# A change to a kernel

A Trainium2 kernel in raw Bass. Each change is traced through the code before it is run; then its result is given, and at the end why.

## The inputs

From the reference program:

~~~python
D_MODEL = 1024
BATCH = 1
SEQ = 256
DEPTH = 1
GLA_HEADS = 4
GLA_DK = 64
GLA_DV = 128
GLA_RANK = 16
GLA_TAU = 16.0
GLA_CHUNK = 64
MOBA_HEADS = 8
MOBA_HD = 64
MOBA_BLOCK = 256
MOBA_TOPK = 3
MOBA_QCHUNK = 64
ROPE_THETA = 10000.0
MIX_WIDTH = GLA_HEADS * GLA_DV + MOBA_HEADS * MOBA_HD
IN_SPLITS = (GLA_HEADS * GLA_DK, GLA_HEADS * GLA_DK, GLA_HEADS * GLA_DV, GLA_HEADS * GLA_DV,
             GLA_RANK, MOBA_HEADS * MOBA_HD, MOBA_HEADS * MOBA_HD, MOBA_HEADS * MOBA_HD)
IN_WIDTH = sum(IN_SPLITS)
PEER_HEADS = 8
PEER_NKEYS = 128
PEER_N = PEER_NKEYS * PEER_NKEYS
PEER_QDIM = 256
PEER_TOPK = 16
PEER_TOKCHUNK = 128
EPS = 1e-6
DEPTH_2 = 2
PLE_DIM = 256
BLOCK = 128
SB_HEADS = 8
SB_DIM = 64
SB_WIDTH = SB_HEADS * SB_DIM
HG_HEADS = 4
HG_DK = 128
HG_DV = 128
HG_QK = HG_HEADS * HG_DK
HG_V = HG_HEADS * HG_DV
HG_CHUNK = 64
AB_SPLITS = [SB_WIDTH] * 3 + [HG_QK] * 2 + [HG_V] * 2
AB_IN = sum(AB_SPLITS)
AB_OUT = SB_WIDTH + HG_V
SW_HEADS = 16
SW_KV_HEADS = 4
def setup_inputs(seed=0):
    out = dict(first_inputs(seed))
    for name, value in second_inputs(seed + 1).items():
        if name != "x":
            out[name + "_2"] = value
    return out
def setup_inputs(seed=0):
    import zlib
    import numpy as np
    out = dict(_drawn_inputs(seed))
    spreads = {}
    factors = {'gla_b_alpha': 2.838,
     'gla_out_norm_w': 4.944,
     'moba_q_norm_w': 8.0,
     'moba_k_norm_w': 8.0,
     'mix_scale': 5.554,
     'norm2_w': 25.589,
     'mix_norm_2': 3.925,
     'hg_out_norm_2': 7.07,
     'q_norm_2': 8.0,
     'k_norm_2': 8.0,
     'sinks_2': 64.0,
     'ffn_norm_2': 3.456,
     'ffn_conv_b_2': 3.612,
     'ple_norm_2': 64.0,
     'rel_bias_2': 4.992}
    for name, (base, spread) in spreads.items():
        noise = np.random.default_rng([zlib.crc32(name.encode()), seed]).standard_normal(out[name].shape)
        drawn = base * np.exp(spread * noise) if base else spread * noise
        out[name] = __import__('jax').numpy.asarray(drawn.astype(out[name].dtype))
    for name, factor in factors.items():
        out[name] = (out[name] * factor).astype(out[name].dtype)
    return out
~~~

## The kernel

This version passes the check below. Parts that the changes do not touch are left out, as marked.

~~~python
from contextlib import ExitStack
import numpy as np
import concourse.bass as bass
from concourse import mybir
F32 = mybir.dt.float32
F32R = mybir.dt.float32r
U32 = mybir.dt.uint32
ALU = mybir.AluOpType
ACT = mybir.ActivationFunctionType
AX = mybir.AxisListType.X
P = 128
D = 1024
S = 256
TT = S // P
KC = D // P
# ... lines 16 to 19 left out
PH, NKEYS, TOPK = 8, 128, 16
UNITS = TT * PH
# ... lines 22 to 25 left out
BANK = 512
# ... lines 27 to 53 left out
def tile_job(name, n, t):
    if name == "win":
        if n in (1, 5):
            return (J[f"win_{n}"], J[f"win_{n}b"])[t]
        return t + (J["win"] if n == 0 else J["win_2"] if n == 2 else J["win_3"] + 2 * (n - 3))
    if name in ("wout", "about", "cout"):
        return J[name + "_last"] if n == t == 1 else J[name] + 2 * t + n
    if name == "ab":
        return J[f"ab_{n}b"] if t and f"ab_{n}b" in J else J[f"ab_{n}"] + t
    if name.startswith("gate"):
        return (J[name + "_first"], J[name + "_mid"], J[name], J[name] + 1)[2 * t + n]
    if n == 2:
        return J["c_2b"] if t else J["c_2"]
    return J[name + "_first"] if n == t == 0 else J[name] + 2 * n + t - 1
# ... lines 68 to 71 left out
def shape_constants():
# ... lines 73 to 75 left out
    cols, at = [], {}
# ... lines 77 to 115 left out
def build(nc, a, out, at):
    ctx = ExitStack()
    with ctx:
        sems = {}
        def sem(name):
            if name not in sems:
                sems[name] = ctx.enter_context(nc.semaphore(name))
            return sems[name]
        def sb(name, shape, dt=F32):
            return ctx.enter_context(nc.sbuf_tensor(name, shape, dt))
        SLOT, HALF = 4096, 2048
        O_RAW, O_HI, O_LO, O_SCR, O_XN, O_X, O_T, O_PROJ, O_A, O_B, O_END = np.cumsum(
# ... lines 128 to 130 left out
        def place(name, shape, col, dt=F32):
            return nc.alloc_sbuf_tensor_at(name, shape, dt, offset=base + 4 * col)
        RAW = place("weights_raw", [P, 2 * SLOT], O_RAW)
        WHI = place("weights_hi", [P, 2 * SLOT], O_HI, F32R)
        WLO = place("weights_lo", [P, 2 * SLOT], O_LO, F32R)
        ROWS = place("expert_rows", [P, 6 * SLOT], O_RAW)
        SCR = place("scratch", [P, 4096], O_SCR)
        XN = place("x_norm", [P, TT, D], O_XN)
        X = place("x_res", [P, TT, D], O_X)
# ... lines 140 to 145 left out
        PROJ = place("proj", [P, 7168], O_PROJ)
        HHI = place("hidden_hi", [P, FT, S], O_PROJ, F32R)
        HLO = place("hidden_lo", [P, FT, S], O_SCR, F32R)
        PROJ_RAW = place("ple_proj_raw", [P, HALF], O_SCR + 2048)
        PROJ_HI = place("ple_proj_hi", [P, HALF], O_PROJ, F32R)
        PROJ_LO = place("ple_proj_lo", [P, HALF], O_PROJ + 2048, F32R)
        A = place("work_a", [P, 4096], O_A)
# ... lines 153 to 155 left out
        C = sb("consts", [P, sum(n for _, n in at.values())])
# ... lines 157 to 163 left out
        PS = ctx.enter_context(nc.psum_tensor("ps", [P, 8, BANK], F32))
# ... lines 165 to 169 left out
        zeros = causal_add[:, 0:P]
        NORM_COL = {0: 0, 1: 64, 2: 8, 3: 24, 4: 40, 5: 16, 6: 32, 7: 48}
        MIX_COL = {0: 56, 1: None, 2: None}
        LATE = (0, 2, 4, 5, 7)
# ... lines 174 to 188 left out
        def window_weights(u, b, n=1):
            o = b % 8 * P
            cols = proj_c[:, b // 8, o:o + n * P] if u % 2 else A[:, 2048 + o:2048 + o + n * P]
# ... lines 192 to 223 left out
        N2W = PROJ[:, 4096:5120]
# ... lines 225 to 251 left out
        XP = PS[:, XP_BANK:XP_BANK + 2, :]
# ... lines 253 to 257 left out
        SP_BANKS = [L0[:, m // 2, (m % 2) * BANK:(m % 2 + 1) * BANK] for m in range(4)] + [
            SCR[:, m * BANK:(m + 1) * BANK] for m in range(2)]
# ... lines 260 to 272 left out
        CT = A[:, 0:2048].rearrange("p (q n) -> p q n", q=4)
        UP_SUM = A[:, 2048:4096].rearrange("p (q n) -> p q n", q=4)
        GATE = A[:, 2048:4096].rearrange("p (t n) -> p t n", t=TT)
        PIN = B[:, 0:1024].rearrange("p (l t n) -> p l t n", l=2, t=TT)
# ... lines 277 to 285 stand in the diff
        def cols512(m, c0, n=512):
            return m[:, c0:c0 + n].rearrange("(c p) n -> p c n", p=P)
        w_in, ab_in, c_in = a["w_in"][0], a["ab_w_in_2"][0], a["c_w_in_2"][0]
        up_w, down_w = a["ffn_up_2"], a["ffn_down_2"]
# ... lines 290 to 292 left out
        AB_ORDER = [0, 1, 4, 3, 2, 5, 6]
        C_ORDER = [2, 0, 1]
        RING = 4
# ... lines 296 to 298 left out
        def chunk(name, n, slots, m, c0):
            return [(name, 2 * n + h, slots[h], m[h * BANK:(h + 1) * BANK, c0:c0 + BANK].rearrange("(c p) n -> p c n", p=P))
                    for h in range(2)]
        def ffn_and_ple(l):
# ... lines 303 to 306 left out
            at = off + FT + FP
            gate = [x for n in range(2)
                    for x in chunk(f"gate{l}", n, [(at + 2 * n + h) % RING for h in range(2)], a["ple_gate_2"][l], 512 * n)]
            return up + down + gate + [(f"proj{l}", 0, RING, a["ple_proj_2"][l].rearrange("(c p) n -> p c n", p=P))]
# ... lines 311 to 317 stand in the diff
        PIECES += [x for n in range(2) for x in chunk("cout", n, ((3, 0), (1, 2))[n], a["c_w_out_2"][0], 512 * n)]
        PIECES += ffn_and_ple(1)
        class Piece:
# ... lines 321 to 334 stand in the diff
            w.count, w.landed = uses[h], 16 * dmas[r]
            if name.startswith("down"):
                w.used = (sem("down_used"), (FP - 1) * int(name[-1]) + n + 1) if n < FP - 1 else (pe_done, END[name + "_1"])
            elif name.startswith("up"):
                w.used = (pe_done, J[name] + 2 * n + 2)
            elif name == "query":
                w.used = (pe_done, query_job(n) + 1)
            elif name.startswith("proj"):
                w.used = (pe_done, END[name + "_1"])
            else:
                w.used = (pe_done, tile_job(name, n // 2, 1) + 1)
            holder[h] = raw_holder[r] = (name, n)
            pieces[name, n] = w
        def part(t, c):
            return t[:, :].rearrange("p (c n) -> p c n", c=c)
        def up_parts(j0, q):
            b, o = (j0 + 2 * q) % 8, UP_SUM[:, q, :].rearrange("p (g t) -> p g t", g=2)
            if b < 7:
                return [(o, PS[:, b:b + 2, :])]
            return [(o[:, g:g + 1, :], PS[:, (b + g) % 8:(b + g) % 8 + 1, :]) for g in range(2)]
        def split_hi(eng, copy, name, n):
            w = pieces[name, n]
            eng.wait_ge(raw_loaded[w.r], w.landed)
            if w.before is not None:
                eng.wait_ge(*pieces[w.before].used)
            copy(w.hi[:, :], w.raw[:, :]).then_inc(hi_ready[w.h], 1)
        def split_lo(eng, name, n):
            w = pieces[name, n]
            eng.wait_ge(raw_loaded[w.r], w.landed)
            eng.wait_ge(hi_ready[w.h], w.count)
            eng.tensor_tensor(w.lo[:, :], w.raw[:, :], w.hi[:, :].bitcast(F32), ALU.subtract).then_inc(lo_ready[w.h], 1)
# ... lines 366 to 372 left out
        def _(sp):
            def free(name, n):
                b = pieces[name, n].raw_before
                if b is not None:
                    sp.wait_ge(hi_ready[pieces[b].h], pieces[b].count)
                    sp.wait_ge(lo_ready[pieces[b].h], pieces[b].count)
            def load(name, n):
                w = pieces[name, n]
                free(name, n)
                sp.dma_start(part(w.raw, w.src.shape[1]), w.src).then_inc(raw_loaded[w.r], 16)
            sp.dma_start(C[:, 0:P], a["c_small"][:, 0:P]).then_inc(sem("ident_loaded"), 16)
            for t in range(TT):
                sp.dma_start(X[:, t, :], a["x"][0, t * P:(t + 1) * P, :]).then_inc(sem(f"x_loaded{t}"), 16)
# ... lines 386 to 391 left out
            sp.dma_start(C[:, P:], a["c_small"][:, P:]).then_inc(sem("const_loaded"), 16)
# ... lines 393 to 406 left out
            for p in range(4, 12):
                load("win", p)
            for p in halves(0):
                load("wout", p)
# ... lines 411 to 414 left out
            for p in halves(1):
                load("wout", p)
            for n in range(4):
                load("query", n)
            sp.wait_ge(evac_done, END["mb_O1"])
            sp.dma_start(N2W, a["norm2_w"][0].partition_broadcast(P)).then_inc(sem("n2w_loaded"), 16)
            sp.dma_start(SKN, a["peer_subkeys"][0].rearrange("h q k d -> k (h q) d")).then_inc(sem("subkeys_loaded"), 16)
            load("query", 4)
            sp.wait_ge(pe_done, END["subk_rest"])
            load("query", 5)
# ... lines 425 to 435 stand in the diff
            for p in halves(0):
                load("about", p)
            sp.wait_ge(pe_done, END["hg_L5"])
            sp.wait_ge(sem("h_bexp"), 1)
            for p in halves(1):
                load("about", p)
            def ffn_loads(l):
                def load_up(h, col):
                    src = up_w[l].rearrange("(c p) (g n) -> p c g n", p=P, g=2)
                    dst = RAW[:, h * HALF:(h + 1) * HALF].rearrange("p (c g n) -> p c g n", c=KC, g=2)
                    for g in range(2):
                        sp.dma_start(dst[:, :, g, :], src[:, :, g, bass.ds(col, P)]).then_inc(raw_loaded[h], 16)
                def peeled(n):
                    free(f"up{l}", n)
                    load_up(pieces[f"up{l}", n].h, n * P)
                for n in range(RING):
                    peeled(n)
                with sp.Fori(1, UP_BODIES) as i:
                    for q in range(RING):
                        w = pieces[f"up{l}", q]
                        sp.wait_ge(hi_ready[w.h], i + (w.count - 1))
                        sp.wait_ge(lo_ready[w.h], i + (w.count - 1))
# ... lines 458 to 460 left out
                for n in range(FP):
                    load(f"down{l}", n)
# ... lines 463 to 482 left out
            for t in range(TT):
                sp.wait_ge(sem("ple_added"), 2 * TT + 2 * t + 2)
                sp.dma_start(out[0, t * P:(t + 1) * P, :], X[:, t, :]).then_inc(sem("out_written"), 16)
            sp.wait_ge(sem("out_written"), 16 * TT)
        @block.gpsimd
        def _(pool):
            def split(name, n):
                w = pieces[name, n]
                pool.wait_ge(raw_loaded[w.r], w.landed)
                pool.wait_ge(hi_ready[w.h], w.count)
                for c0 in range(0, HALF, BANK):
                    c = slice(c0, c0 + BANK)
                    ins = pool.tensor_tensor(w.lo[:, c], w.raw[:, c], w.hi[:, c].bitcast(F32), ALU.subtract)
                ins.then_inc(lo_ready[w.h], 1)
# ... lines 497 to 527 left out
            pool.tensor_tensor(XN[:, 0], XN[:, 0], N2W, ALU.mult).then_inc(sem("tokens_scaled"), 1)
# ... lines 529 to 537 left out
            def query_split(n):
                w = pieces["query", n]
                pool.wait_ge(hi_ready[w.h], w.count)
                pool.wait_ge(lo_ready[w.h], w.count)
            def first_pairs():
                pool.wait_ge(sem("idx_ready"), 1)
                for n in range(TOPK):
                    if n < 4:
                        query_split(n)
                    elif n == 4:
                        pool.wait_ge(*pieces["query", 0].used)
                    elif n in (6, 7, 8):
                        query_split((6, 7, 5)[n - 6])
                    elif n in (9, 11):
                        pool.wait_ge(*pieces["query", 6 if n == 9 else 7].used)
# ... lines 553 to 555 left out
            def pairs(u, q, blocks=4):
                hold("idx_ready", u + 1)
                for b in range(blocks):
                    hold("rows_summed", u * 4 + (b - 3))
# ... lines 560 to 563 left out
            with pool.Fori(1, UNITS // 2 - 1) as i:
                pairs(i * 2, 0)
                pairs(i * 2 + 1, 1)
            pairs(UNITS - 2, 0)
            pairs(UNITS - 1, 1, 3)
            pool.wait_ge(sem("rows_summed"), 4 * UNITS - 4)
            for n in range(12, 16):
# ... lines 571 to 580 stand in the diff
            pool.wait_ge(sem("h_silu"), 2)
            gated_gain(HG_GAIN, proj_ab[:, :, 3072:3584])
            for l in range(2):
                for n in range(2, RING):
                    split(f"up{l}", n)
                def hidden(i, tiles):
                    for q in range(tiles):
                        pool.wait_ge(sem("silu_done"), i * RING + (FT * l + q + 1))
                        g, u = CT[:, q, 0:S], CT[:, q, S:2 * S]
                        hi = HHI[:, :, :].rearrange("p c t -> p (c t)")[:, bass.ds(i * (RING * S) + q * S, S)]
                        lo = HLO[:, :, :].rearrange("p c t -> p (c t)")[:, bass.ds(i * (RING * S) + q * S, S)]
                        pool.tensor_tensor(hi, g, u, ALU.mult).then_inc(sem("hidden_hi_ready"), 1)
# ... lines 593 to 595 left out
                        pool.tensor_tensor(lo, g, hi.bitcast(F32), ALU.subtract).then_inc(sem("hidden_ready"), 1)
# ... lines 597 to 613 left out
        def _(act):
# ... lines 615 to 624 left out
            def x_hi(j, col=None, pairs=PAIRS, jobs=(0, 1, 2, 3)):
                for n in jobs:
                    m = pairs[n]
                    act.wait_ge(pe_done, j + n + 1)
                    if col is None:
                        ins = act.copy(XHI[:, 2 * m:2 * m + 2, :], PS[:, (j + n) % 8, :].rearrange("p (c t) -> p c t", c=2))
                    for c in range(0 if col is None else 2):
                        f = 2 * m + c
                        ins = nc.scalar.activation(XHI[:, f, :], PS[:, (j + n) % 8, c * S:(c + 1) * S], ACT.Copy,
                                                   scale=VEC[:, col + f:col + f + 1])
                    ins.then_inc(sem("x_hi_ready"), 1)
            def sqrt_table():
                nc.scalar.activation(SS[:, 94:95], eps_col, ACT.Sqrt)
# ... lines 638 to 650 stand in the diff
                                     scale=1.0 / D).then_inc(sem("half_mean"), 1)
                act.wait_ge(sem("squares"), 2 * root_of)
                act.wait_ge(sem("half_mean"), root_of)
                nc.scalar.activation(SS[:, 2 + t:3 + t], SS[:, 97 + 2 * t:98 + 2 * t], ACT.Sqrt, bias=SS[:, 100 + t:101 + t],
                                     scale=1.0 / D).then_inc(sem("norm_root"), 1)
# ... lines 656 to 659 left out
                for m in range(2):
                    cols = slice(m * BANK, (m + 1) * BANK)
                    nc.scalar.activation(xn[:, t, cols], X[:, t, cols], ACT.Copy, scale=SS[:, 2 + t:3 + t]).then_inc(xn_ready[t], 1)
            def added(job):
                return (evac_done, job + 1)
            def norm_hi(k, t, parts=(0, 1)):
                for half in parts:
                    j = J[f"norm{k}_{t}"] + half
                    act.wait_ge(pe_done, j + 1)
                    for c in range(4):
                        f = 4 * half + c
                        col = NORM_COL[k] + f
                        ins = nc.scalar.activation(XHI[:, f, t * P:(t + 1) * P], PS[:, j % 8, c * P:(c + 1) * P], ACT.Copy,
                                                   scale=VEC[:, col:col + 1])
                    ins.then_inc(sem("norm_hi_ready"), 1)
            def split(name, n):
                split_hi(act, act.copy, name, n)
# ... lines 677 to 714 left out
            act.wait_ge(evac_done, tile_job("win", 4, 1) + 1)
            nc.scalar.activation(proj_in[:, :, 1024:1536], proj_in[:, :, 1024:1536], ACT.Silu).then_inc(sem("silu_gate"), 1)
            att_no = [0]
            def exp_unit(t, sink=None):
                u, cols = att_no[0], (t + 1) * P
# ... lines 720 to 729 left out
            def weights_out(j, t, u=None):
                for m in range(2 * (t + 1)):
# ... lines 732 to 734 left out
                    act.copy(dst, PS[:, (j + m) % 8, :].rearrange("p (b t) -> p b t", b=4)).then_inc(evac_done, 1)
# ... lines 736 to 767 left out
            for m in range(3):
                j = J["subk_rest"] + m
                act.wait_ge(pe_done, j + 1)
                act.copy(SKT[:, 4 * m + 4:4 * m + 8, :], PS[:, j % 8, :].rearrange("p (b t) -> p b t", b=4)).then_inc(evac_done, 1)
            act.wait_ge(sem("head_done"), 2)
            act.copy(HEAD[:, 1], PS[:, J["query_0"] % 8, 0:2 * P]).then_inc(sem("head_copied"), 1)
            def query_cols(m):
# ... lines 775 to 779 left out
                else:
                    d, src = qT[:, 2 * m:2 * m + 2, :], PS[:, j % 8, :]
# ... lines 782 to 795 left out
            def diag(u, b, wait=True):
                act.wait_ge(sem("weights_ready"), u * 4 + (b + 1))
                if wait:
                    act.wait_ge(sem("rows_summed"), u * 4 + (b - 3))
# ... lines 800 to 802 left out
            def act_unit(u, q, last=False):
                if not last:
                    gate_exp(u + 1)
                for b in range(4):
# ... lines 807 to 815 stand in the diff
            for n in range(4, 8):
                split("query", n)
                query_cols(n - 2)
            weights(0, 0, 0)
# ... lines 820 to 823 left out
            for m in range(1, 8):
# ... lines 825 to 827 left out
                act.copy(SCORE[:, m * BANK:(m + 1) * BANK], PS[:, j % 8, :]).then_inc(evac_done, 1)
# ... lines 829 to 831 left out
            act_unit(1, 1)
            with act.Fori(1, UNITS // 2 - 1) as i:
                act_unit(i * 2, 0)
                act_unit(i * 2 + 1, 1)
# ... lines 836 to 849 stand in the diff
                act.wait_ge(sem("sb_z"), 4 + 2 * n)
                nc.scalar.activation(t, z, ACT.Abs).then_inc(sem("sb_abs"), 1)
            for n, t in enumerate((L0, L1)):
                act.wait_ge(sem("sb_abs"), n + 1)
                nc.scalar.activation(t, t, ACT.Exp, scale=-1.0).then_inc(sem("sb_expabs"), 1)
            for n, t in enumerate((L0, L1)):
                act.wait_ge(sem("sb_expabs"), n + 1)
                nc.scalar.activation(t, t, ACT.Ln, bias=1.0).then_inc(sem("sb_log"), 1)
            for p in range(10, 12):
                split("ab", p)
# ... lines 860 to 863 left out
            for p in range(12, 14):
                split("ab", p)
# ... lines 866 to 872 left out
            for n, L in enumerate(LEVELS[:3]):
# ... lines 874 to 879 left out
            for n in range(3, 6):
                for m in range(2):
# ... lines 882 to 884 left out
                    nc.scalar.activation(hE[n][:, m * BANK:(m + 1) * BANK], PS[:, j % 8, :], ACT.Exp).then_inc(evac_done, 1)
# ... lines 886 to 890 left out
            def act_ffn(l, k, name):
                j0 = J[f"up{l}"]
                residual_norm(k, name, [(f"up{l}", 0), (f"up{l}", 1)])
                def up_copy(n):
                    p, t = n % 2, n // 2
                    act.wait_ge(sem("up_tokens_done"), 4 * l + n + 1)
                    act.copy(UP_TOKENS[:, (2 * p + t) * S:(2 * p + t + 1) * S],
                             PS[:, (j0 + 2 + 4 * t + p) % 8, 0:S]).then_inc(sem("up_copied"), 1)
# ... lines 899 to 904 left out
                def step(i, tiles, more):
# ... lines 906 to 908 left out
                    for q in range(tiles):
# ... lines 910 to 917 left out
                        if more is None:
                            w = pieces[f"up{l}", q]
                            act.wait_ge(raw_loaded[w.h], i * 32 + (w.landed + 32))
                            act.copy(w.hi[:, :], w.raw[:, :]).then_inc(hi_ready[w.h], 1)
# ... lines 922 to 983 left out
            def window_columns(j, n, dst):
                for m in range(n):
                    act.wait_ge(pe_done, j + m + 1)
                    act.wait_ge(evac_done, j + m)
                    act.copy(dst[:, 2 * m:2 * m + 2, :],
                             PS[:, (j + m) % 8, :].rearrange("p (c t) -> p c t", c=2)).then_inc(evac_done, 1)
# ... lines 990 to 1025 left out
        def _(v):
# ... lines 1027 to 1089 left out
            def norm_lo(k, t, parts=(0, 1)):
                v.wait_ge(evac_done, J[f"norm{k}_{t}"])
# ... lines 1092 to 1155 left out
            def head_norms(view, n, ss, rs, gain, rope=None, ready=None, waiting=None, between=None):
# ... lines 1157 to 1222 left out
            def logits(j, t, add, sink=None):
                u, cols = att_no[0], (t + 1) * P
# ... lines 1225 to 1277 left out
            def moba_keys():
                gla_sums()
                moba_qk(1, waiting=gla_scaled, between=last_splits)
# ... lines 1281 to 1322 left out
            def route_stage(n, u, q, early=False):
# ... lines 1324 to 1327 left out
                if n == 0:
                    v.sem_clear(sem("route_step"))
                    nc.vector.tensor_copy(R[:, 0:256], PROJ[:, bass.ds(u * 256, 256)]).then_inc(sem("route_step"), 1)
# ... lines 1331 to 1372 left out
                elif n == 13:
                    nc.vector.scalar_tensor_tensor(out=r_idx[:, q], in0=r_i[:, 0], scalar=float(NKEYS), in1=r_i[:, 1],
                                                   op0=ALU.mult, op1=ALU.add).then_inc(sem("idx_ready"), 1)
# ... lines 1376 to 1390 left out
            def tokens_to_psum(t):
                tokens, gain = (x.rearrange("p (m n) -> p m n", m=2) for x in (XN[:, t], N2W))
# ... lines 1393 to 1396 left out
            def dot(u, b, k, tokens=XP):
                n = 4 * b + k
                v.wait_ge(pair_loaded[n], u * 16 + 16)
                rows = pair_buf[n][:, 0:D]
# ... lines 1401 to 1403 left out
                if k == 3:
                    ins.then_inc(sem("dots_done"), 1)
            def first_dots(b):
                if b >= 2:
# ... lines 1408 to 1414 stand in the diff
                        n = 4 * b + k
                        dot(u, b, k)
                        if n < 7 and finish:
                            if n < 5:
                                route_stage(n + 9, u + 1, 1 - q)
                            if n >= 4:
# ... lines 1421 to 1426 stand in the diff
            v.wait_ge(evac_done, j)
            freed(nc.vector.tensor_copy(SCORE[:, 2 * P:BANK], bank(j)[:, 2 * P:]), j, wait=True)
            for n in range(4, 6):
                split_lo(v, "query", n)
            v.wait_ge(sem("tokens_scaled"), 1)
            first_dots(0)
            for n in range(6, 8):
                split_lo(v, "query", n)
# ... lines 1435 to 1442 left out
            vec_unit(1, 1)
            with v.Fori(1, PH // 2) as i:
                vec_unit(i * 2, 0)
                vec_unit(i * 2 + 1, 1)
            v.wait_ge(sem("dots_done"), 4 * PH)
            tokens_to_psum(1)
            with v.Fori(PH // 2, UNITS // 2 - 1) as i:
                vec_unit(i * 2, 0)
                vec_unit(i * 2 + 1, 1)
            for m in range(2):
                residual(J["peer_0"] + m, 0, m)
# ... lines 1454 to 1460 stand in the diff
                step(nc.vector.scalar_tensor_tensor(out=X[:, 1, :], in0=pair_buf[12 + k][:, D:2 * D], scalar=r_wt[:, 1, k:k + 1],
# ... lines 1462 to 1471 stand in the diff
            def h_log_f():
                v.wait_ge(sem("h_log"), 2)
                step(nc.vector.scalar_tensor_tensor(out=hf, in0=hf, scalar=0.0, in1=hLN, op0=ALU.min, op1=ALU.subtract), "h_logf")
# ... lines 1475 to 1477 left out
            def relative(n):
                L, bt, e, _, _ = level(n)
                ref = bt[:, :, L - 1:L].broadcast_to([P, 4 * S // (2 * L), 2 * L])
                step(nc.vector.tensor_tensor(e, bt, ref, ALU.subtract), "h_rel")
            def operands(n):
                L, _, e, qv, kv = level(n)
# ... lines 1484 to 1499 left out
            def sb_logits():
                at_add = at["before_add"][0]
                for m in range(6):
                    j = J["sb_Z"] + m
                    heads, cols = (2, S) if m < 4 else (4, P)
# ... lines 1505 to 1573 left out
            def vec_ffn(l, k, name):
# ... lines 1575 to 1577 left out
                def conv(i, tiles, more):
                    for q in range(tiles):
# ... lines 1580 to 1584 left out
                        if more is None:
                            w = pieces[f"up{l}", (q - 1) % RING]
                            v.wait_ge(hi_ready[w.h], i + (w.count + (1 if q else 0)))
                            nc.vector.tensor_tensor(w.lo[:, :], w.raw[:, :], w.hi[:, :].bitcast(F32),
                                                    ALU.subtract).then_inc(lo_ready[w.h], 1)
# ... lines 1590 to 1660 left out
            def window_columns(m, t):
                j = tile_job("c", m, t)
                c = C_ORDER[m]
                freed(nc.vector.tensor_scalar(proj_c[:, t, c * BANK:(c + 1) * BANK], bank(j), root_col(t), None, ALU.mult), j, wait=True)
# ... lines 1665 to 1716 left out
        def _(pe):
# ... lines 1718 to 1721 left out
            def spin(j, n, cols=S):
                b = bank(j)
                for _ in range(n):
                    pe.matmul(b[:, 0:cols], ident, C[:, 0:cols], start=True, stop=True)
# ... lines 1726 to 1742 left out
            def norm_T(k, t):
                xn = X if k in LATE else XN
                for half in range(2):
# ... lines 1746 to 1749 left out
                    elif k in LATE:
                        pe.wait_ge(evac_done, J[{2: "peer", 4: "down0", 7: "down1"}[k] + f"_{t}"] + half + 1)
# ... lines 1752 to 1754 left out
                    transposes(J[f"norm{k}_{t}"] + half, [xn[:, t, (4 * half + c) * P:(4 * half + c + 1) * P] for c in range(4)])
            def product(o, x, w, first, last):
                pe.matmul(o, x[0], w[0], start=first, stop=False)
                pe.matmul(o, x[0], w[1], start=False, stop=False)
                return pe.matmul(o, x[1], w[0], start=False, stop=last)
            def xs(c, rows):
                return XHI[:, c, rows], XLO[:, c, rows]
            def x_both(c):
                x = X_BOTH[:, c * S:(c + 1) * S]
                return bass.AP(x.tensor, x.offset, [list(x.ap[0]), [O_B + 2048 - O_T, 2], [1, S]])
            def split_weights(name, n, c):
                w = pieces[name, n]
                pe.wait_ge(lo_ready[w.h], w.count)
                return part(w.hi, c), part(w.lo, c)
            def dense_tile(name, n, t, x_ready=(None, None), between=None, parts=(0, 1)):
                j = tile_job(name, n, t)
                b = bank(j) if 0 in parts else PS[:, j % 8, :]
                for half in parts:
                    if half and between:
                        between()
                    if x_ready[half] is not None:
                        pe.wait_ge(evac_done, x_ready[half])
                    hi, lo = split_weights(name, 2 * n + half, 4)
                    for c in range(4):
                        f = 4 * half + c
                        ins = product(b, xs(f, slice(t * P, (t + 1) * P)), (hi[:, c, :], lo[:, c, :]), f == 0, f == KC - 1)
                if 1 in parts:
                    ins.then_inc(pe_done, 1)
            def normed(k, t):
                return J[f"norm{k}_{t}"] + 1, J[f"norm{k}_{t}"] + 2
            def dense_chunk(name, n):
                for t in range(TT):
                    dense_tile(name, n, t)
            def residual_dense(name, k, ready, behind=None, between=None, behind_norm=None, idle=0):
                if between:
                    dense_tile(name, 0, 0, ready, parts=(0,))
                    between()
                    dense_tile(name, 1, 0, parts=(0,))
                    dense_tile(name, 0, 0, ready, parts=(1,))
                    dense_tile(name, 1, 0, parts=(1,))
                else:
                    dense_tile(name, 0, 0, ready)
                    dense_tile(name, 1, 0)
                dense_tile(name, 0, 1)
                norm_T(k, 0)
                dense_tile(name, 1, 1)
                if behind:
                    behind()
                spin(J[f"norm{k}_1"], idle)
# ... lines 1804 to 1808 left out
            pe.transpose(PS[:, J["vecs"], 0:72], VROW[0:72, :], ident[0:72, 0:72]).then_inc(pe_done, 1)
# ... lines 1810 to 1874 left out
            def logits(j, t, pair, variant, queries=QT):
                cols = (t + 1) * P
# ... lines 1877 to 1933 left out
            def head_tokens(t, j):
                hi, lo = split_weights("query", 0, KC)
# ... lines 1936 to 1958 left out
            def queries(m):
                hi, lo = split_weights("query", m, KC)
# ... lines 1961 to 1983 left out
            def sum_rows(u, t, last=False):
                for b in range(3 if last else 4):
                    if last and b == 2:
                        for _ in range(4):
                            for acc in accs:
                                pe.matmul(acc[:, 0:S], zeros, C[:, 0:S], start=False, stop=False, skip_group_check=True)
                    pe.wait_ge(sem("diag_ready"), u * 4 + (b + 1))
                    for k in range(4):
                        n = 4 * b + k
                        rows = pair_buf[n][:, D:2 * D]
                        for m in range(2):
                            ins = pe.matmul(PS[:, (J[f"peer_{t}"] + m) % 8, :], DIAG[b][:, k, :],
                                            rows[:, m * BANK:(m + 1) * BANK], start=False, stop=False, skip_group_check=True)
                    ins.then_inc(sem("rows_summed"), 1)
            for t in range(TT):
                accs = [bank(J[f"peer_{t}"] + m) for m in range(2)]
                for acc in accs:
                    pe.matmul(acc, zeros, C[:, 0:BANK], start=True, stop=False, skip_group_check=True)
# ... lines 2002 to 2006 left out
                if t:
                    norm_T(2, 0)
                    sum_rows(UNITS - 2, t)
# ... lines 2010 to 2022 stand in the diff
            pe.wait_ge(evac_done, END["ab_1"])
            qk_T(J["sb_T"], columns(proj_ab, 0, 8))
            dense_tile("ab", 2, 1)
# ... lines 2026 to 2038 left out
            for n in range(3, 5):
                dense_chunk("ab", n)
            dense_tile("ab", 5, 0)
            pe.wait_ge(sem("sb_plus"), 2)
            for m in range(4):
                b = bank(J["sb_C"] + m)
                pe.matmul(b, incl, SP_BANKS[m], start=True, stop=False, skip_group_check=True)
                pe.matmul(b.rearrange("p (h t) -> p h t", h=2)[:, :, P:S], ones, L1[:, 2 * m:2 * m + 2, :],
                          start=False, stop=True, skip_group_check=True).then_inc(pe_done, 1)
# ... lines 2048 to 2050 left out
            dense_tile("ab", 5, 1)
            dense_tile("ab", 6, 0)
# ... lines 2053 to 2067 left out
            dense_tile("ab", 6, 1)
# ... lines 2069 to 2123 left out
            def up_tokens(l, p, t):
                hi, lo = split_weights(f"up{l}", p, KC)
                b = bank(J[f"up{l}"] + 2 + 4 * t + p)
                pe.wait_ge(evac_done, END[f"norm{(3, 6)[l]}_{t}"])
# ... lines 2128 to 2140 left out
            def ffn(l, k, ple):
                j0 = J[f"up{l}"]
                def up_tiles(i, tiles, first=0, inside=None):
                    for q in range(first, tiles):
                        w = pieces[f"up{l}", q]
                        pe.wait_ge(lo_ready[w.h], i + w.count)
                        hi, lo = (part(t, KC).rearrange("p c (g n) -> p c g n", g=2) for t in (w.hi, w.lo))
# ... lines 2148 to 2168 left out
                def down_tile(n, t):
                    pe.wait_ge(sem("hidden_ready"), FT * l + 2 * n + 2)
                    hi, lo = split_weights(f"down{l}", n, 2)
                    rows = slice(t * P, (t + 1) * P)
                    accs = [bank(J[f"down{l}_{t}"] + m) for m in range(2)]
                    for r in range(2):
                        c = 2 * n + r
                        for m in range(2):
                            cols = slice(m * BANK, (m + 1) * BANK)
# ... lines 2178 to 2192 left out
            def ple(l, k):
# ... lines 2194 to 2198 left out
                def proj(t):
                    hi, lo = split_weights(f"proj{l}", 0, 2)
                    pe.wait_ge(evac_done, END[f"pT{l}"])
                    rows = slice(t * P, (t + 1) * P)
                    for m in range(2):
                        cols = slice(m * BANK, (m + 1) * BANK)
# ... lines 2205 to 2287 left out
~~~

## The check

Each version is built for the chip and then run in the instruction-level simulator with its race detector on. The run must end, and the outputs must be finite and agree with the reference within bounds. A version can fail by a data race, a semaphore race, a deadlock, NaN or inf, wrong values, a read of memory that it has not written, or a refusal by the build. The simulator fills memory that was never written with NaN and refuses most reads of bytes that still belong to an earlier tile.

## Change 1, to the kernel above

~~~diff
--- before.py
+++ after.py
@@ -277,9 +277,9 @@
         PER = 3 * P - 1
         bias_scratch = nc.dram_tensor("bias_scratch", (SWH, P * PER), F32, kind="Internal").ap()
         pe_done, evac_done = sem("pe_done"), sem("evac_done")
-        raw_loaded = [sem(f"raw_loaded{h}") for h in range(9)]
-        hi_ready = [sem(f"hi_ready{h}") for h in range(5)]
-        lo_ready = [sem(f"lo_ready{h}") for h in range(5)]
+        raw_loaded = [sem(f"raw_loaded{h}") for h in range(11)]
+        hi_ready = [sem(f"hi_ready{h}") for h in range(11)]
+        lo_ready = [sem(f"lo_ready{h}") for h in range(11)]
         xn_ready = [sem(f"xn_ready{t}") for t in range(TT)]
         pair_loaded = [sem(f"pair_loaded{n}") for n in range(TOPK)]
         last_v_loaded = [sem(f"last_v_loaded{k}") for k in range(4)]
@@ -311,7 +311,7 @@
         PIECES = [x for n, c in enumerate(WIN_ORDER) for x in chunk("win", n, ((2, 3), (0, 1))[n % 2], w_in, in_cols[c])]
         PIECES += [x for n in range(2) for x in chunk("wout", n, ((0, 1), (2, 3))[n], a["w_out"][0], 512 * n)]
         PIECES += [("query", n, n if n < RING else 2 + n % 2, cols512(a["peer_w_query"][0], 256 * n, 256)) for n in range(8)]
-        PIECES += [x for n, c in enumerate(AB_ORDER) for x in chunk("ab", n, ((0, 1), (2, 3))[n % 2], ab_in, 512 * c)]
+        PIECES += [x for n, c in enumerate(AB_ORDER) for x in chunk("ab", n, ((0, 1), (2, 3))[n % 2] if n else (9, 10), ab_in, 512 * c)]
         PIECES += [x for n in range(2) for x in chunk("about", n, ((0, 1), (2, 3))[n], a["ab_w_out_2"][0], 512 * n)]
         PIECES += ffn_and_ple(0)
         PIECES += [x for n in range(3) for x in chunk("c", n, ((1, 2), (3, 0))[n % 2], c_in, 512 * C_ORDER[n])]
@@ -321,14 +321,19 @@
             pass
         QUERY_RAW = {RING + 1: PROJ[:, 1024:1024 + HALF], RING + 2: SCR[:, 0:HALF],
                      RING + 3: ROWS[:, 5 * HALF:6 * HALF], RING + 4: ROWS[:, 9 * HALF:10 * HALF]}
-        pieces, holder, raw_holder, uses, dmas = {}, [None] * 5, [None] * 9, [0] * 5, [0] * 9
+        AB_HI = [place(f"ab_first_hi{n}", [P, HALF], (O_XN, O_RAW + HALF)[n], F32R) for n in range(2)]
+        AB_FIRST = {9: (PROJ[:, 0:HALF], AB_HI[0], PROJ_HI), 10: (PROJ[:, HALF:2 * HALF], AB_HI[1], PROJ_LO)}
+        pieces, holder, raw_holder, uses, dmas = {}, [None] * 11, [None] * 11, [0] * 11, [0] * 11
         for name, n, h, src in PIECES:
             w = Piece()
             r = n + 1 if name == "query" and n >= RING else h
             w.h, w.r, w.src, w.before, w.raw_before = h, r, src, holder[h], raw_holder[r]
             w.cols = slice(h * HALF, (h + 1) * HALF)
-            w.raw, w.hi, w.lo = (PROJ_RAW, PROJ_HI, PROJ_LO) if h == RING else (t[:, w.cols] for t in (RAW, WHI, WLO))
-            if r > RING:
+            if h in AB_FIRST:
+                w.raw, w.hi, w.lo = AB_FIRST[h]
+            else:
+                w.raw, w.hi, w.lo = (PROJ_RAW, PROJ_HI, PROJ_LO) if h == RING else (t[:, w.cols] for t in (RAW, WHI, WLO))
+            if r > RING and h < RING:
                 w.raw = QUERY_RAW[r]
             uses[h] += 1
             dmas[r] += 2 if name.startswith("up") else 1
@@ -425,11 +430,15 @@
             sp.wait_ge(*pieces["query", 1].used)
             for n in range(6, 8):
                 load("query", n)
-            sp.wait_ge(sem("rows_summed"), 4 * UNITS - 3)
+            sp.wait_ge(sem("idx_ready"), UNITS)
             for p in halves(0):
                 load("ab", p)
+            sp.wait_ge(sem("rows_summed"), 4 * UNITS - 3)
             sp.wait_ge(last_v_loaded[3], 16)
-            for p in range(2, 14):
+            for p in range(2, 5):
+                load("ab", p)
+            sp.wait_ge(*pieces["ab", 1].used)
+            for p in range(5, 14):
                 load("ab", p)
             sp.wait_ge(sem("h_logf"), 1)
             sp.dma_start(SCR[:, 2048:2048 + 3 * P], a["c_levels"][:, 6 * P:9 * P]).then_inc(sem("spans_loaded"), 16)
@@ -571,10 +580,10 @@
                 gather(pair_buf[n][:, 0:D], a["peer_u"][0], 1, n, pair_loaded[n])
             for n in range(12, 16):
                 gather(pair_buf[n][:, D:2 * D], a["peer_v"][0], 1, n, last_v_loaded[n - 12])
-            split("ab", 0)
+            split("ab", 1)
             pool.wait_ge(sem("rows_summed"), 4 * UNITS - 1)
             pool.wait_ge(sem("rows_added"), 4)
-            for p in (2, 3, 5, 7, 9, 11, 13):
+            for p in (5, 7, 9, 11, 13):
                 split("ab", p)
             pool.wait_ge(sem("h_sufexp"), 1)
             chunk_keys(hKST, hSF, 512, hKK)
@@ -638,13 +647,14 @@
             norm_no, roots = [0, 0], {}
             def norm_root(k, t, first, second):
                 xn = XN_PLE if k in (4, 7) else XN
+                squares = [(N2W if k == 2 else xn[:, t])[:, m * BANK:(m + 1) * BANK] for m in range(2)]
                 root_of = 2 * norm_no[t] + t + 1
                 norm_no[t] += 1
                 act.wait_ge(*first)
-                nc.scalar.activation(xn[:, t, 0:BANK], X[:, t, 0:BANK], ACT.Square,
+                nc.scalar.activation(squares[0], X[:, t, 0:BANK], ACT.Square,
                                      accum_out=SS[:, 96 + 2 * t:97 + 2 * t]).then_inc(sem("squares"), 1)
                 act.wait_ge(*second)
-                nc.scalar.activation(xn[:, t, BANK:D], X[:, t, BANK:D], ACT.Square,
+                nc.scalar.activation(squares[1], X[:, t, BANK:D], ACT.Square,
                                      accum_out=SS[:, 97 + 2 * t:98 + 2 * t]).then_inc(sem("squares"), 1)
                 act.wait_ge(sem("squares"), 2 * root_of - 1)
                 nc.scalar.activation(SS[:, 100 + t:101 + t], SS[:, 96 + 2 * t:97 + 2 * t], ACT.Identity, bias=eps_col,
@@ -807,9 +817,9 @@
                     weights(u, q, b)
                     if not (last and b == 3):
                         diag(u, b)
-                    if last and b == 2:
-                        act.wait_ge(sem("rows_summed"), 4 * UNITS - 2)
-                        split("ab", 0)
+                    if last and b == 1:
+                        act.wait_ge(sem("rows_summed"), 4 * UNITS - 3)
+                        split("ab", 1)
             gate_exp(0)
             query_cols(1)
             query_cols(0)
@@ -836,14 +846,15 @@
             norm_root(2, 0, added(J["peer_0"]), added(J["peer_0"] + 1))
             act_unit(UNITS - 2, 0)
             norm_hi(2, 0)
+            split("ab", 0)
             act_unit(UNITS - 1, 1, last=True)
-            split("ab", 1)
             sqrt_table()
             act.wait_ge(sem("rows_summed"), 4 * UNITS - 1)
-            split("ab", 2)
             norm_hi(2, 1)
+            for p in range(2, 4):
+                split("ab", p)
             norm_root(2, 1, added(J["peer_1"]), added(J["peer_1"] + 1))
-            for p in range(3, 10):
+            for p in range(4, 10):
                 split("ab", p)
             hq, hf, hg = proj_ab[:, :, 1536:2048], proj_ab[:, :, 2048:2560], proj_ab[:, :, 3072:3584]
             for n, (z, t) in enumerate(((ZL0, L0), (Z1, L1))):
@@ -1408,7 +1419,7 @@
                     v.wait_ge(sem("gelu_done"), b - 1)
                 for k in range(4):
                     dot(0, b, k, XN[:, 0].rearrange("p (m n) -> p m n", m=2))
-            def vec_unit(u, q, finish=True, start=True):
+            def vec_unit(u, q, finish=True, start=True, behind=None):
                 for b in range(4):
                     v.wait_ge(sem("gelu_done"), u * 4 + (b - 1))
                     for k in range(4):
@@ -1421,6 +1432,8 @@
                                 route_stage(n + 10, u + 1, 1 - q)
                         if n >= 7 and start:
                             route_stage(n - 7, u + 2, q)
+                    if behind and b == 1:
+                        split_lo(v, *behind)
             route_stages(0, 0, range(17))
             split_lo(v, "query", 3)
             j = J["score"]
@@ -1454,7 +1467,7 @@
             norm_rstd(0)
             vec_unit(UNITS - 2, 0, start=False)
             norm_lo(2, 0)
-            vec_unit(UNITS - 1, 1, finish=False, start=False)
+            vec_unit(UNITS - 1, 1, finish=False, start=False, behind=("ab", 0))
             v.wait_ge(sem("weights_ready"), 4 * UNITS)
             for k in range(4):
                 v.wait_ge(last_v_loaded[k], 16)
@@ -1462,10 +1475,12 @@
                                                     in1=X[:, 1, :], op0=ALU.mult, op1=ALU.add), "rows_added")
             for m in range(2):
                 residual(J["peer_1"] + m, 1, m)
-            split_lo(v, "ab", 1)
             norm_lo(2, 1)
+            for p in range(2, 4):
+                split_lo(v, "ab", p)
             norm_rstd(1)
             v.wait_ge(sem("norm_rstd"), rstd_no[0])
+            v.wait_ge(*pieces["ab", 1].used)
             hq, hf, hi, hg = (proj_ab[:, :, 1536 + 512 * n:2048 + 512 * n] for n in range(4))
             def h_abs():
                 step(nc.vector.scalar_tensor_tensor(out=hLN, in0=hf, scalar=-1.0, in1=hf, op0=ALU.mult, op1=ALU.max), "h_abs")
@@ -2010,13 +2025,8 @@
                     sum_rows(UNITS - 1, t, True)
                 for acc in accs:
                     pe.matmul(acc[:, 0:P], zeros, ident, start=False, stop=True, skip_group_check=True).then_inc(pe_done, 1)
-            j = tile_job("ab", 0, 0)
-            spin(j, 8)
-            dense_tile("ab", 0, 0, normed(2, 0), parts=(0,))
-            for _ in range(8):
-                pe.matmul(PS[:, j % 8, 0:S], zeros, C[:, 0:S], start=False, stop=False, skip_group_check=True)
+            dense_tile("ab", 0, 0, normed(2, 0))
             norm_T(2, 1)
-            dense_tile("ab", 0, 0, normed(2, 0), parts=(1,))
             dense_tile("ab", 0, 1, normed(2, 1))
             dense_chunk("ab", 1)
             dense_tile("ab", 2, 0)
~~~

### Trace

1. Hunks in order.
- Semaphore lists: `raw_loaded`, `hi_ready` and `lo_ready` grow to 11 entries.
- `PIECES`: "ab" chunk 0 moves from slots (0, 1) to (9, 10).
- Piece table: slot 9 has raw PROJ 0:2048, hi at O_XN and lo `PROJ_HI`. Slot 10 has raw PROJ 2048:4096, hi at RAW slot 1 and lo `PROJ_LO`.
- SP: ab 0 and 1 load after `idx_ready` 16; ab 2 to 4 after `rows_summed` 61 and `last_v_loaded[3]`; ab 5 and later also wait for ab 1's `used`.
- Pool: the lo splits become 1, 5, 7, 9, 11, 13.
- ACT: squares of norm 2 go to N2W; the hi splits of ab 0 to 3 move.
- Vector: lo splits of ab 0, 2 and 3; one new wait on ab 1's `used`.
- PE: the spin and zero matmuls go, and ab tile (0, 0) is issued whole before `norm_T(2, 1)`.

2. Slot tables. Query raws use r = n + 1, up to 8, so 9 and 10 are unshared. `if r > RING and h < RING` keeps `QUERY_RAW[9]` from being indexed. Counts come from `uses` and `dmas`, so slots 0 and 1 renumber themselves. The semaphore lists grow by 2 + 6 + 6 = 14; the total cannot be formed. `w.lo[:, c]` and `part(w.hi, c)` work on a whole tensor, as slot 4 already does with `PROJ_HI`.

3. Does the early load overwrite scores still being read? `route_stage` 0 copies `PROJ[:, bass.ds(u * 256, 256)]`; for u = 15 that is 3840:4096. The sixteenth `idx_ready` comes from stage 13 of unit 15, later on Vector. Stages 14 to 16 are left out. On the printed lines the read precedes the DMA. Lo overwrites raw in place, element over the same element, after `hi_ready[w.h]` has shown the ACT copy complete. That closes for both slots.

4. Are both new hi regions free? XN is read by `tokens_to_psum(1)`; Vector then reaches `residual(J["peer_0"] + m, 0, m)`, and ACT waits for that through `added(J["peer_0"])` before `split("ab", 0)`. `norm_T(2, ..)` takes X because 2 is in `LATE`. Squares no longer touch XN. RAW slot 1 matches expert row buffer 1 if the `query_split(n)` order for n < 4 is the buffer order; the table is left out. Block 0 of unit 15 is summed at 4·15 + 1 = 61, and ACT waits for `4 * UNITS - 3` = 61. SP overwrites RAW slot 1 with ab 5 only after ab 1's `used`. Closed on what is printed.

5. Squares in N2W, PROJ 4096:5120: readers are Pool's early scaling and `tokens_to_psum`, both ahead of the peer_0 residual that ACT waits for. The t = 1 squares follow the t = 0 ones on ACT with `squares` waits between. The [P, 512] shapes agree. This closes.

6. Can the moved splits deadlock? ACT needs raw 9 before unit 15; that needs `idx_ready` 16, made during Vector's unit 14 from stages n + 9, n = 0..4, whose gate and gelu ACT work is already issued. At b = 1 of unit 15 ACT waits for 61, which PE reaches from `diag_ready` 61, issued at b = 0. Vector's `behind` at b = 1 needs only hi 9. No cycle. Lo splits are 0, 2, 3 on Vector and 1 on Pool, one each.

7. hi 2 and 3 are now written before `norm_root(2, 1)`. Does slot 3 hold a late row buffer? From `pool.wait_ge(*pieces["query", 6 if n == 9 else 7].used)`, buffers 9 and 10 appear to be slot 2's hi and lo, and 11 and 12 slot 3's. ACT has waited for 4·UNITS − 1 = 63, which covers buffers 8 to 11. Vector writes lo 3 after its own row additions. The mapping is left out, so this rests on inference; nothing printed contradicts it.

8. PE order against `pe_done`. Before the change:
`dense_tile("ab", 0, 0, normed(2, 0), parts=(0,))`, `norm_T(2, 1)`, then `parts=(1,)`. Only part 1 has `ins.then_inc(pe_done, 1)`. So the increments came as norm2_1 half 0, half 1, tile (0, 0), tile (0, 1). Let x = `J["norm2_1"]`. Is x really numbered below `J["ab_0"]`? The table is left out and is not in the diff. Vector settles it: `residual(J["peer_1"] + m, 1, m)` is followed by `norm_lo(2, 1)`, which begins with `v.wait_ge(evac_done, J[f"norm{k}_{t}"])`. No printed ACT or Vector line evacuates an ab tile before that point. Had ab_0 been numbered below x, that wait would need its evacuation first. So peer_1 ends at x, norm2_1 is x and x + 1, and ab tile (0, 0) is x + 2.

9. After the change PE issues `dense_tile("ab", 0, 0, normed(2, 0))` first. With peer_1 closed, `pe_done` = x. Tile (0, 0) raises it to x + 1, the transposes to x + 2 and x + 3, tile (0, 1) to x + 4. The total is right, but the order is not.

10. Who waits for x + 1? ACT's `norm_hi(2, 1)`: `j = J[f"norm{k}_{t}"] + half`, `act.wait_ge(pe_done, j + 1)`, then reads `PS[:, j % 8, ...]`. For half 0 the wait is x + 1, now met by ab tile (0, 0). For half 1 it is x + 2, met by the first transpose group while the second still writes bank (x + 1) % 8.

11. Does another wait on ACT restore the order? Before `norm_hi(2, 1)` ACT waits for `rows_summed` 63, which says nothing of the transposes. `norm_root(2, 1)`, with its wait on the residual, now as before comes later. `norm_T(2, 1)` for its part waits on `evac_done` of peer_1 on PE, and nothing in that chain leads to ACT. So ACT's read of bank x % 8 and PE's transposes into it are unordered. The Trainium skill's page "PSUM — Partial Sum Buffer" says that two engines on the same bank × quadrant at once raise a collision and can return wrong data.

12. Other users of the shifted counts: ab 1's `used` is `tile_job("ab", 0, 1) + 1` = x + 4, reached only after tile (0, 1), so Vector's and SP's new waits hold. PE's `normed(2, 1)` waits count evacuations and would pass on wrongly read data.

13. Weighing. The memory moves close or rest on unprinted tables. The certain fault is the exchanged completion order of tile (0, 0) and `norm_T(2, 1)` with unchanged job numbers: ACT reads the transpose banks on the wrong increment. All increments are PE's own in order, so this is an unordered PSUM access. Stale values would be its consequence if no detector ran; the forecast is that the race detector meets the PSUM read against the transposes first.

Verdict before the run: it fails with a data race (chance of passing: 6 in 100).

### Result

The version failed with a data race.

~~~text
PsumBankConflict: PSUM bank conflict (core 0): Activation READ(ps) and the earlier PE WRITE(ps) both use PSUM bank 2, partitions 0-31, and nothing orders them: the earlier instruction is PE instruction #1611 and engine Activation is only synchronized with PE instructions through #1607.
Prior Instruction I-7397 :  PE Matmult out=[dt.float32@ps_set+1408:[[4096, 128], [1, 128]]] in=[dt.float32@consts_set:[[1302, 128], [1, 128]], dt.float32@x_res_55_set+1408:[[2048, 128], [1, 128]]] start_tensor_calc=True stop_tensor_calc=True is_transpose=True tile_size=(128, 128) tile_position=(0, 0)  update:S[pe_done]++1
Current Instruction I-1974 : ACT Activation wait:S[pe_done]>=91 out=[dt.float32r@x_normT_57_set+128:[[17408, 128], [1, 128]]] in=[dt.float32@ps_set+1024:[[4096, 128], [1, 128]], 0, dt.float32@vec_cols_set+8:[[72, 128], [1, 1]], 0] func=ActivationFunctionType.Copy 
~~~

## Trying a fix

Steps 8 to 10 found it: x is 90. Activation's `pe_done` >= 91 is met by tile (0, 0), ordering it only through PE #1607; transpose #1611 still writes bank 2. The tile's counted half must follow `norm_T(2, 1)`; `parts` supplies that without renumbering jobs.

~~~diff
--- before.py
+++ after.py
@@ -2026,6 +2026,7 @@
                 for acc in accs:
                     pe.matmul(acc[:, 0:P], zeros, ident, start=False, stop=True, skip_group_check=True).then_inc(pe_done, 1)
-            dense_tile("ab", 0, 0, normed(2, 0))
+            dense_tile("ab", 0, 0, normed(2, 0), parts=(0,))
             norm_T(2, 1)
+            dense_tile("ab", 0, 0, normed(2, 0), parts=(1,))
             dense_tile("ab", 0, 1, normed(2, 1))
             dense_chunk("ab", 1)
~~~

Only part 1 increments `pe_done`, so 91 and 92 again mean the two transpose groups, 93 tile (0, 0) and 94 tile (0, 1). The open accumulation stays in its own bank, as before the change. Spin and zero matmuls stay removed, and the early loads and new slots stay. The remaining risk is a memory overlap in left-out tables, among the moved splits or the evacuations into PROJ, that the first fault hid. Chance of passing: 83 in 100.

The patched version passed the check.

The run bears out the cause: with the tile's increment behind the transposes the check passes. Nothing was run on a chip. The patch cures the fault and gives up issuing the tile's second half before `norm_T(2, 1)`. "counted half must follow" is too strong: only its last product carries `ins.then_inc(pe_done, 1)`. The counts 91 to 94 need one increment per transpose group, from the left-out `transposes`; the message shows it for the first group. No hunk was tested alone.

## Why change 1 failed

The deciding rule comes from the code: a job's increment must not come later among PE's `pe_done` increments than its number says, since `norm_hi` waits for `j + 1` with a fixed j. Before the change, `parts=(1,)`, which carries the tile's increment, stood behind `norm_T(2, 1)`. A chip would be harmed as well: ACT could read the bank early, and the PSUM page gives a collision error and wrong read data (not run).

The trace in hindsight. Steps 8 to 10 decided it and hold: "Tile (0, 0) raises it to x + 1", while `norm_hi(2, 1)` half 0 waits for x + 1. The trace left x without a value; the wait for 91 in the message gives 90.

The result settles the doubt whether `J["norm2_1"]` precedes the ab tile. The patched version keeps the slot moves, the N2W squares and the moved splits, so the doubts of steps 3 to 7 close for the simulator only. Step 4's row buffer 1 and step 7's placing of buffers 9 to 12 rested on a left-out table, step 3 on left-out stages 14 to 16.

To carry over. When a change moves a block that increments a shared job counter past another such block, list the increments in the new issue order and compare each with the fixed count that its consumers wait for: none may come later than that count. A correct total hides exchanged positions.
